# A change to a kernel

A Trainium2 kernel in raw Bass. Each change is traced through the code before it is run; then its result is given, and at the end why.

## The inputs

From the reference program:

~~~python
D_MODEL = 1024
BATCH = 1
SEQ = 256
DEPTH = 2
HEAD_DIM = 64
ROPE_THETA = 500000.0
ROPE_FRAC = 4
EPS = 1e-6
Q_BLOCK = 128
A_WIDTH = D_MODEL // 2
A_GROUPS = 4
A_GDIM = A_WIDTH // A_GROUPS
A_CHUNK = 128
B_HEADS = 8
B_QK_DIM = 32
B_V_DIM = 2 * B_QK_DIM
B_WIDTH = B_HEADS * B_V_DIM
C_WIDTH = D_MODEL // 2
C_KERNEL = 31
D_HEADS = 8
D_KV_GROUPS = 2
D_WIDTH = D_HEADS * HEAD_DIM
CMP_BLOCK = 32
CMP_STRIDE = 16
CMP_HIDDEN = 2 * HEAD_DIM
SLC_BLOCK = 64
SLC_TOPK = 16
WINDOW = 512
MEM_TOKENS = 256
M_HEADS = 4
M_WIDTH = M_HEADS * HEAD_DIM
MIX_WIDTH = A_WIDTH + B_WIDTH + M_WIDTH
EVEN_SPLITS = (A_WIDTH, A_WIDTH, A_WIDTH,
               2 * B_HEADS * B_QK_DIM, 2 * B_HEADS * B_QK_DIM, B_WIDTH, B_WIDTH,
               M_WIDTH, M_WIDTH)
ODD_SPLITS = (C_WIDTH, C_WIDTH, C_WIDTH,
              D_WIDTH, 6 * D_KV_GROUPS * HEAD_DIM, 3 * D_HEADS, D_WIDTH,
              M_WIDTH, M_WIDTH)
EVEN_IN = sum(EVEN_SPLITS)
ODD_IN = sum(ODD_SPLITS)
D_RNN = D_MODEL
def setup_inputs(seed=0):
    out = dict(first_inputs(seed))
    for name, value in second_inputs(seed + 1).items():
        if name != "x":
            out[name + "_2"] = value
    return out
def setup_inputs(seed=0):
    import zlib
    import numpy as np
    out = dict(_drawn_inputs(seed))
    spreads = {}
    factors = {'mem_norm': 7.841,
     'l0_a_vnorm': 4.243,
     'l0_b_qnorm': 2.963,
     'l0_b_knorm': 2.703,
     'l0_b_lk1': 2.986,
     'l0_b_lq2': 8.0,
     'l0_b_subln': 3.196,
     'l0_m_qnorm': 8.0,
     'l0_m_knorm': 8.0,
     'l1_c_conv_b': 3.689,
     'l1_c_norm': 3.106,
     'l1_d_qnorm': 7.143,
     'l1_d_knorm': 7.319,
     'l1_d_cmp_pos_k': 8.0,
     'l1_d_cmp_pos_v': 8.0,
     'l1_m_qnorm': 8.0,
     'l1_m_knorm': 8.0,
     'norm_mix_g_2': 2.896,
     'norm_ffn_g_2': 3.319,
     'lru_ba_2': 8.0,
     'lru_bx_2': 5.959,
     'kv_ada_b_2': 6.417,
     'kv_norm_g_2': 8.0,
     'mla_kv_latent_g_2': 8.0,
     'mla_q_latent_g_2': 8.0,
     'final_g_2': 2.812}
    for name, (base, spread) in spreads.items():
        noise = np.random.default_rng([zlib.crc32(name.encode()), seed]).standard_normal(out[name].shape)
        drawn = base * np.exp(spread * noise) if base else spread * noise
        out[name] = __import__('jax').numpy.asarray(drawn.astype(out[name].dtype))
    for name, factor in factors.items():
        out[name] = (out[name] * factor).astype(out[name].dtype)
    return out
~~~

## The kernel

This version passes the check below. Parts that the changes do not touch are left out, as marked.

~~~python
import math
from contextlib import ExitStack
import numpy as np
import concourse.bass as bass
# ... lines 5 to 10 stand in the diff
ACT = mybir.ActivationFunctionType
AX = mybir.AxisListType
P = 128
S = 256
NT = S // P
D = 1024
KD = D // P
EPS = 1e-6
NEG = -1e30
TINY = 1.1754944e-38
B_HEADS, B_DK, B_DV = 8, 32, 64
M_HEADS, HD = 4, 64
D_HEADS, D_GROUPS = 8, 2
A_GROUPS = 4
C_KERNEL, C_BLOCKS = 31, 4
CMP_BLOCK, CMP_STRIDE = 32, 16
N_CMP = (S - CMP_BLOCK) // CMP_STRIDE + 1
MIX = 1280
KMIX = MIX // P
LAM_INIT = 0.8 - 0.6 * math.exp(-0.3)
ROPE_THETA, ROPE_THETA_2 = 500000.0, 10000.0
EVEN_IN, ODD_IN = 4096, 3864
CONV_WIDTH, LRU_HEADS = 4, 4
MLA_HEADS, QK_NOPE, QK_ROPE, V_HEAD = 16, 64, 32, 64
QK = QK_NOPE + QK_ROPE
Q_LORA, KV_LORA = 384, 256
PEER_HEADS, N_KEYS, TOPK = 8, 128, 16
SLOTS = PEER_HEADS * TOPK
TWO_PI = 2.0 * math.pi
EVEN_RANGES = [(0, 1024, "gelu_tanh"), (1024, 1536, "silu"), (1536, 3072, "copy"), (3072, 3584, "silu"),
               (3584, 3840, "copy"), (3840, 4096, "silu")]
ODD_RANGES = [(0, 512, "copy"), (512, 1024, "sigmoid"), (1024, 1536, "silu"), (1536, 2816, "copy"),
              (2816, 2840, "sigmoid"), (2840, 3352, "silu"), (3352, 3608, "copy"), (3608, 3864, "silu")]
FUNCS = {"gelu_tanh": ACT.Gelu_apprx_tanh, "silu": ACT.Silu, "sigmoid": ACT.Sigmoid, "copy": ACT.Copy}
VECTORS = [("mem_norm", 8), ("l0_norm", 8), ("l1_norm", 8), ("l0_a_bs", 4), ("l1_c_conv_w", 124),
           ("l1_c_conv_b", 4), ("norm_mix_g_2", 16), ("norm_ffn_g_2", 16), ("kv_norm_g_2", 8),
           ("lru_conv_w_2", 32), ("lru_conv_b_2", 8), ("lru_ba_2", 8), ("lru_bx_2", 8),
           ("lru_lambda_2", 8), ("c_2", 8),
           ("ada_b_2", 96), ("kv_ada_b_2", 16)]
def rope_constants():
    pos = np.arange(S, dtype=np.float32)
    end = (np.arange(N_CMP) * CMP_STRIDE + CMP_BLOCK - 1).astype(np.float32)
    out = {}
    for name, p, half in (("rope4", pos, 4), ("rope8", pos, 8), ("ropec", end, 8)):
        inv = (np.float32(ROPE_THETA) ** (-np.arange(half, dtype=np.float32) / half)).astype(np.float32)
        ang = (p[:, None] * inv[None, :]).astype(np.float32)
        out[name] = np.concatenate([np.cos(ang), np.sin(ang)], axis=1).astype(np.float32)
    half = QK_ROPE // 2
    out["freqs"] = (np.float32(ROPE_THETA_2) ** (-np.arange(half, dtype=np.float32) / half)).astype(np.float32)
    return out
class Ordered:
    def __init__(self, own, counts):
        self.own, self.counts, self.eng = own, counts, None
    def on(self, eng):
        self.eng = eng
        return self
    def __call__(self, ins, sem=None, wait=True):
        sem = self.own if sem is None else sem
        ins.then_inc(sem, 1)
        n = self.counts.get(sem.num, 0) + 1
        self.counts[sem.num] = n
        if wait:
            self.eng.wait_ge(sem, n)
        return n
def build(nc, I, out, upto=99):
    ctx = ExitStack()
    counts = {}
    lasting = lambda name: ctx.enter_context(nc.semaphore(name))
    of_stage, cleared = [], []
    def sem(name):
        of_stage.append(nc.alloc_semaphore(name))
        return of_stage[-1]
    class StageBlock:
        def __enter__(self):
            self.block = nc.Block()
            return self.block.__enter__()
        def __exit__(self, *exc):
            self.block.__exit__(*exc)
            for s in cleared:
                nc.release_semaphore(s)
# ... lines 91 to 108 left out
    ident = place("ident", [P, P])
# ... lines 110 to 151 left out
    banks = [nc.alloc_psum_tensor(f"bank{i}", [P, 512], F32) for i in range(8)]
# ... lines 153 to 216 left out
    def acc_bank(g):
        return banks[g % 4]
# ... lines 219 to 242 left out
    class Modulation:
# ... lines 244 to 275 left out
        def turn(self, pe, upto_step):
            while (self.turned + 1) * KD <= upto_step:
# ... lines 278 to 281 left out
                for j in range(4):
                    last = nc.tensor.transpose(banks[4 + n % 2][:, j * P:(j + 1) * P],
                                               mod_acc[:, n % 2, j * P:(j + 1) * P], ident[:, :])
                last.then_inc(mod_turned, 1)
                self.turned += 1
        def reduce(self, f, dve, upto_step):
            while (self.reduced + 1) * KD <= upto_step:
                n = self.reduced
                dve.wait_ge(mod_turned, n + 1)
                f(nc.vector.tensor_reduce(MOD[:, 4 * n:4 * n + 4], banks[4 + n % 2][:, :].rearrange("p (a b) -> p a b", a=4),
# ... lines 292 to 308 left out
        before = lambda j: m0 + sum(plan[:max(j, 0)])
# ... lines 310 to 502 left out
    def norm_transpose(src, dst, jobs, width=D):
# ... lines 504 to 512 left out
        with StageBlock() as block:
            @block.scalar
            def _(act):
# ... lines 516 to 523 left out
                for k in range(1, K, 2):
                    act.wait_ge(tr_done, k + 1)
                    got = banks[4 + k % 4][:, 0:S]
# ... lines 527 to 534 left out
            def _(dve):
# ... lines 536 to 541 left out
                for k in range(0, K, 2):
                    dve.wait_ge(tr_done, k + 1)
                    got = banks[4 + k % 4][:, 0:S]
# ... lines 545 to 552 left out
            def _(pe):
                pe.wait_ge(xn_dve, 1)
                pe.wait_ge(xn_act, 1)
                for k in range(K):
# ... lines 557 to 559 left out
                    for t in range(NT):
                        last = nc.tensor.transpose(banks[4 + k % 4][:, t * P:(t + 1) * P],
                                                   xn[:, t, k * P:(k + 1) * P], ident[:, :])
                    last.then_inc(tr_done, 1)
        zone.at = mark
    def transpose_all(pieces, loads=()):
# ... lines 566 to 571 left out
        with StageBlock() as block:
# ... lines 573 to 576 left out
            def _(pe):
                if loads:
                    pe.wait_ge(small_loaded, v0)
                for i, (dst, src) in enumerate(pieces):
# ... lines 581 to 584 left out
                    nc.tensor.transpose(banks[i % 8][0:c, 0:r], src, ident[0:r, 0:r]).then_inc(tr_done, 1)
            def body(eng, who, get):
                f = get.on(eng)
                for i, (dst, src) in enumerate(pieces):
# ... lines 589 to 592 left out
                    if who == "a":
                        ins = nc.scalar.activation(dst, banks[i % 8][0:c, 0:r], ACT.Copy)
                    else:
                        ins = nc.vector.tensor_copy(dst, banks[i % 8][0:c, 0:r])
# ... lines 597 to 628 left out
                d = todo[i - 2][3]
                means = ss[0:p, 0, at[i - 2]]
                eng.wait_ge(dve_order, summed_last[i - 2])
                last = i - 2 == len(todo) - 1
                f(nc.vector.tensor_scalar(means, means, 1.0 / d, EPS, ALU.mult, ALU.add), mean_done if last else None,
                  wait=last)
        eng.wait_ge(dve_order, counts[dve_order.num])
        inverse_root(f, ss[0:p, 0, 0:c], ss[0:p, 1, 0:c], ss[0:p, 2, 0:c], mean_done, root_done, eng)
        scaled = None
        for i in range(len(todo) + 1):
            now = None
            if i < len(todo):
                src, dst, _, d = todo[i]
                G = src.shape[1]
                now = f(nc.vector.tensor_tensor(dst, src, ss[0:p, 1, at[i]].unsqueeze(2).broadcast_to([p, G, d]), ALU.mult),
                        wait=False)
            if i >= 1:
                src, dst, gain, d = todo[i - 1]
                G = src.shape[1]
                if len(gain.shape) == 2:
                    gain = gain[0:p].unsqueeze(1).broadcast_to([p, G, d])
                eng.wait_ge(dve_order, scaled)
                f(nc.vector.tensor_tensor(dst, dst, gain, ALU.mult), wait=i == len(todo))
            scaled = now
    def group_roots(f, eng, ss, todo, mean_done, root_done):
        p, c = todo[0][0].shape[0], sum(src.shape[1] for src, _, _, _ in todo)
        eng.wait_ge(mean_done, 1)
        f(nc.scalar.activation(ss[0:p, 1, 0:c], ss[0:p, 0, 0:c], ACT.Sqrt), root_done)
    def ropes(f, eng, todo, half, tmp):
        before = None
        room = tmp.shape[1] // 2
        used = [0, 0]
        for i in range(len(todo) + 1):
            now = None
            if i < len(todo):
                x, cos, sin = todo[i]
                p, G, _ = x.shape
                assert 4 * G * half <= room
                c = cos.unsqueeze(1).broadcast_to([p, G, half])
                s = sin.unsqueeze(1).broadcast_to([p, G, half])
                o = (i % 2) * room
                v = [tmp[0:p, o + a * G * half:o + (a + 1) * G * half].rearrange("p (g h) -> p g h", h=half) for a in range(4)]
                x1, x2 = x[:, :, 0:half], x[:, :, half:2 * half]
                if i >= 2:
                    eng.wait_ge(dve_order, used[i % 2])
                for out, a, b in ((v[0], x1, c), (v[1], x2, s), (v[2], x1, s), (v[3], x2, c)):
                    products = f(nc.vector.tensor_tensor(out, a, b, ALU.mult), wait=False)
                now = (x1, x2, v, products)
            if before is not None:
                x1, x2, v, products = before
                eng.wait_ge(dve_order, products)
                f(nc.vector.tensor_tensor(x1, v[0], v[1], ALU.subtract), wait=False)
                used[(i - 1) % 2] = f(nc.vector.tensor_tensor(x2, v[2], v[3], ALU.add), wait=i == len(todo))
            before = now
    def attention(units):
        if not stage():
            return
        mark = zone.at
        n = Stage.count
        room = HT[:, :, :]
        s_sb, p_sb = ([room[:, 4 * x + y, :] for y in range(4)] for x in range(2))
        s_bank = [banks[x] for x in (0, 1, 6, 7)]
        pt_sb = [zone("probs_t", [P, NT, P]) for _ in range(2)]
        st = zone("softmax_stats", [P, 8, 4])
        scored, maxed, exped, turned, pt_ready, pv_done, out_done, s_taken = (
            sem(f"att{n}_{x}") for x in ("scored", "maxed", "exped", "turned", "pt_ready", "pv_done", "out_done", "s_taken"))
        N = len(units)
        tiles = lambda u: [(k, min(P, u["nk"] - k * P)) for k in range((u["nk"] + P - 1) // P)]
        with StageBlock() as block:
            @block.tensor
            def _(pe):
                for i in range(N + 4):
                    if i < N:
                        u = units[i]
                        if i >= 4:
                            pe.wait_ge(s_taken, i - 3)
                        nc.tensor.matmul(s_bank[i % 4][:, 0:u["nk"]], u["qT"], u["kT"], start=True, stop=True)\
                            .then_inc(scored, 1)
                    if 3 <= i <= N + 2:
                        j, u = i - 3, units[i - 3]
# ... lines 709 to 714 stand in the diff
                        last.then_inc(turned, 1)
                    if i >= 4:
                        j, u = i - 4, units[i - 4]
                        pe.wait_ge(pt_ready, j + 1)
                        if j >= 2:
                            pe.wait_ge(out_done, j - 1)
                        tl = tiles(u)
                        for k, m in tl:
                            last = nc.tensor.matmul(banks[4 + j % 2][:, 0:u["v"][0].shape[1]], pt_sb[j % 2][0:m, k, :],
                                                    u["v"][k], start=(k == 0), stop=(k == len(tl) - 1))
                        last.then_inc(pv_done, 1)
            @block.scalar
            def _(act):
                f = act_f.on(act)
                for i in range(N + 1):
                    if i < N:
                        u = units[i]
                        act.wait_ge(maxed, i + 1)
                        if i >= 4:
                            act.wait_ge(turned, i - 3)
                        f(nc.scalar.activation(p_sb[i % 4][:, 0:u["nk"]], s_sb[i % 4][:, 0:u["nk"]], ACT.Exp,
                                               bias=st[:, i % 8, 0:1], accum_out=st[:, i % 8, 1:2]), exped, wait=False)
                    if i >= 1:
                        j, u = i - 1, units[i - 1]
                        act.wait_ge(turned, j + 1)
                        if j >= 2:
                            act.wait_ge(pv_done, j - 1)
                        m = min(P, u["nk"])
                        w = len(tiles(u)) * P
                        f(nc.scalar.activation(pt_sb[j % 2][0:m, :, :].rearrange("p a b -> p (a b)")[:, 0:w],
                                               banks[2 + j % 2][0:m, 0:w], ACT.Copy), pt_ready, wait=False)
            @block.vector
            def _(dve):
                f = dve_f.on(dve)
                inverted = {}
                for i in range(N + 5):
                    if i < N:
                        u = units[i]
                        nk = u["nk"]
                        s = s_sb[i % 4][:, 0:nk]
                        dve.wait_ge(scored, i + 1)
                        if i >= 4:
                            dve.wait_ge(exped, i - 3)
                        if u["mask"] is None:
                            ins = nc.vector.tensor_scalar(s, s_bank[i % 4][:, 0:nk], u["scale"], None, ALU.mult)
                        else:
                            ins = nc.vector.scalar_tensor_tensor(s, s_bank[i % 4][:, 0:nk], u["scale"], u["mask"],
                                                                 ALU.mult, ALU.add)
                        f(ins, s_taken, wait=False)
                    if 1 <= i <= N:
                        m, u = i - 1, units[i - 1]
                        dve.wait_ge(s_taken, m + 1)
                        ins = nc.vector.tensor_reduce(st[:, m % 8, 0:1], s_sb[m % 4][:, 0:u["nk"]], AX.X, ALU.max, negate=True)
                        if u["guard"]:
                            low = f(ins, wait=False)
                        else:
                            f(ins, maxed, wait=False)
                    if i >= 3 and i - 3 < N:
                        r, u = i - 3, units[i - 3]
                        dve.wait_ge(exped, r + 1)
                        total, inv = st[:, r % 8, 1:2], st[:, r % 8, 2:3]
                        if u["guard"]:
                            f(nc.vector.tensor_scalar(total, total, TINY, None, ALU.max))
                        new_inverse = f(nc.vector.reciprocal(inv, total), wait=False)
                    else:
                        new_inverse = None
                    if 1 <= i <= N and units[i - 1]["guard"]:
                        neg_max = st[:, (i - 1) % 8, 0:1]
                        dve.wait_ge(dve_order, low)
                        f(nc.vector.tensor_scalar(neg_max, neg_max, 1e29, None, ALU.min), maxed, wait=False)
                    if i >= 4 and i - 4 < N and units[i - 4]["coef"] is not None:
                        c, u = i - 4, units[i - 4]
                        inv = st[:, c % 8, 2:3]
                        dve.wait_ge(dve_order, inverted[c])
                        inverted[c] = f(nc.vector.tensor_tensor(inv, inv, u["coef"], ALU.mult), wait=False)
                    if i >= 5:
                        j, u = i - 5, units[i - 5]
                        dve.wait_ge(dve_order, inverted[j])
                        dve.wait_ge(pv_done, j + 1)
                        inv = st[:, j % 8, 2:3]
                        bank = banks[4 + j % 2][:, 0:u["v"][0].shape[1]]
                        if u["add"]:
                            dve.wait_ge(out_done, j)
                            ins = nc.vector.scalar_tensor_tensor(u["out"], bank, inv, u["out"], ALU.mult, ALU.add)
# ... lines 799 to 856 left out
    def pool_constants(f, pool):
        f(nc.gpsimd.memset(ident[:, :], 0.0))
        f(nc.gpsimd.affine_select(out=ident[:, :], in_=ident[:, :], compare_op=ALU.not_equal, fill=1.0, base=0,
# ... lines 860 to 982 left out
    if Stage.count < upto:
# ... lines 984 to 987 left out
        def a_pe(f, pe):
            pe.wait_ge(wmask, 1)
            for t in range(NT):
                for g in range(A_GROUPS):
                    last = nc.tensor.matmul(banks[t][:, g * P:(g + 1) * P], wst[:, g, :],
                                            P0[:, t, 512 + g * P:512 + (g + 1) * P], start=True, stop=True)
                last.then_inc(z_done, 1)
        def a_dve(f, dve):
            for t in range(NT):
                dve.wait_ge(z_done, t + 1)
                for g in range(A_GROUPS):
                    c = slice(g * P, (g + 1) * P)
                    f(nc.vector.scalar_tensor_tensor(mix[:, t, c], banks[t][:, c], C("l0_a_bs", g),
# ... lines 1001 to 1088 left out
    def glu_and_conv(f, dve, j):
# ... lines 1090 to 1095 left out
        if j == TURN_AT + 1:
            for t in range(NT):
                dve.wait_ge(glu_turned, t + 1)
                f(nc.vector.tensor_copy(CT[:, :, PAD + t * P:PAD + (t + 1) * P],
                                        banks[6 + t][:, :].rearrange("p (b c) -> p b c", b=C_BLOCKS)))
# ... lines 1101 to 1113 left out
    def glu_transposes(pe, j):
        if j == TURN_AT:
            for t in range(NT):
                pe.wait_ge(glu_done, t + 1)
                for b in range(C_BLOCKS):
                    last = nc.tensor.transpose(banks[6 + t][:, b * P:(b + 1) * P], P1[:, t, b * P:(b + 1) * P], ident[:, :])
# ... lines 1120 to 1181 left out
    if Stage.count < upto:
# ... lines 1183 to 1197 left out
        def cmp_pe(f, pe):
# ... lines 1199 to 1201 left out
            for i in range(2):
                w = slots[p % 3][:, i * CMP_K * P:(i + 1) * CMP_K * P].rearrange("p (k h) -> p k h", h=P)
                pe.wait_ge(operand_ready, (i + 1) * CMP_BLOCK)
                for k in range(CMP_K):
                    last = nc.tensor.matmul(banks[4 + i][:, 0:n], w[:, k, :],
# ... lines 1207 to 1216 left out
        def cmp_act(f, act):
            for i in range(2):
                act.wait_ge(acc_ready, g0 + i + 1)
                f(nc.scalar.activation(HID[:, i, :, :].rearrange("p g n -> p (g n)"),
                                       banks[4 + i][:, 0:D_GROUPS * N_CMP], ACT.Silu), acc_free["a"], wait=False)
# ... lines 1222 to 1263 left out
    def gate_row(cols):
# ... lines 1265 to 1271 left out
        with StageBlock() as block:
            @block.vector
            def _(dve):
                f = dve_f.on(dve)
                f(nc.vector.memset(ones[:, :], 1.0))
                f(nc.vector.tensor_tensor(diag[:, :, :], ident[:, :].unsqueeze(1).broadcast_to([P, KD, P]),
                                          cols.unsqueeze(2).broadcast_to([P, KD, P]), ALU.mult), diag_ready)
                for i in range(2):
                    dve.wait_ge(row_ready, i + 1)
                    f(nc.vector.tensor_copy(GROW[:, i * 512:(i + 1) * 512], banks[i][:, :]), wait=False)
            @block.tensor
            def _(pe):
                pe.wait_ge(diag_ready, 1)
                for i in range(2):
                    nc.tensor.matmul(banks[i][:, :], ones[:, :],
# ... lines 1287 to 1397 left out
    def peer(l, q_name, gain, shift, gate_cols):
# ... lines 1399 to 1417 left out
        if stage():
# ... lines 1419 to 1425 left out
            with StageBlock() as block:
# ... lines 1427 to 1432 left out
                def _(pe):
                    for h in range(H):
# ... lines 1435 to 1443 left out
                        if h == 0:
                            pe.wait_ge(small_loaded, keys_loaded)
                            for j in range(2 * H):
                                last = nc.tensor.transpose(banks[4 + j // 4][:, (j % 4) * P:(j % 4 + 1) * P], SK[:, j, :],
                                                           ident[:, :])
# ... lines 1449 to 1455 left out
                        for i in range(2):
                            for t in range(NT):
                                c = (i * NT + t) * P
                                last = nc.tensor.matmul(banks[4 + g % 2][:, c:c + P], QT[:, g % 2, i, t * P:(t + 1) * P],
# ... lines 1460 to 1462 left out
                def _(act):
                    f = act_f.on(act)
                    nc.scalar.activation(HTH[:, :, :], HT[:, :, :], ACT.Copy).then_inc(high, 1)
                    for h in range(H):
# ... lines 1467 to 1471 left out
                        if h == 0:
                            for j in range(4):
                                act.wait_ge(keys_turned, j + 1)
                                nc.scalar.activation(SKT[:, 4 * j:4 * j + 4, :].rearrange("p a b -> p (a b)"),
                                                     banks[4 + j][:, :], ACT.Copy).then_inc(keys_t, 1)
# ... lines 1477 to 1480 left out
                        nc.scalar.activation(SC[:, g % 2, :, :, :].rearrange("p i t n -> p (i t n)"),
                                             banks[4 + g % 2][:, :], ACT.Copy).then_inc(sc_ready, 1)
# ... lines 1483 to 1621 left out
        if stage():
# ... lines 1623 to 1628 left out
            with StageBlock() as block:
# ... lines 1630 to 1652 left out
                def _(pe):
                    def step(n, s):
# ... lines 1655 to 1657 left out
                        for u in range(4):
                            last = nc.tensor.matmul(banks[s][:, u * P:(u + 1) * P], O2[:, s, u, :], O1[:, s, u, :],
# ... lines 1660 to 1667 left out
                def _(act):
# ... lines 1669 to 1674 left out
                    def store(n, s):
                        act.wait_ge(built, n + 1)
                        tok = slice(4 * n, 4 * n + 4) if type(n) is int else bass.ds(4 * n, 4)
                        nc.scalar.activation(G[:, :, tok], banks[s][:, :].rearrange("p (t e) -> p e t", t=4), ACT.Copy)\
# ... lines 1679 to 1701 left out
        if stage():
# ... lines 1703 to 1710 left out
            with StageBlock() as block:
# ... lines 1712 to 1724 left out
                def _(pe):
                    def turn(b, k, lap):
                        pe.wait_ge(u_loaded[k], 16 * lap + 16)
                        for half in range(2):
                            at_least(pe, ut_low, 2 * b - 1 + half)
                            for j in range(4):
                                c = 4 * half + j
                                last = nc.tensor.transpose(banks[half][:, j * P:(j + 1) * P],
                                                           UR[:, k, c * P:(c + 1) * P], ident[:, :])
                            last.then_inc(turned, 1)
                    def act_on(b, k):
                        at_least(pe, gelued, b - 1)
                        pe.wait_ge(ut_low, 2 * b + 2)
                        for n, (u, h) in enumerate(((UTH, HTH), (UTH, HTL), (UTL, HTH))):
                            for j in range(KD):
                                last = nc.tensor.matmul(banks[2 + k][:, 0:S], u[:, k, j, :], h[:, j, :],
                                                        start=(n + j == 0), stop=(n == 2 and j == KD - 1))
                        last.then_inc(acted, 1)
                    def apply(b, k, final):
                        pe.wait_ge(v_low, b + 1)
                        pe.wait_ge(weighted, b + 1)
                        for t in range(NT):
                            for n, (w, v) in enumerate(((WH, VH), (WH, VL), (WL, VH))):
                                for half in range(2):
                                    last = nc.tensor.matmul(banks[4 + 2 * t + half][:, :], w[:, t * P:(t + 1) * P],
# ... lines 1750 to 1753 left out
                    for i in range(4):
                        nc.tensor.matmul(banks[4 + i][:, :], WH[:, 0:P], HTH[:, 0:2, :].rearrange("p a b -> p (a b)"),
# ... lines 1756 to 1791 left out
                def _(act):
                    def split_u(b, s):
                        for half in range(2):
                            act.wait_ge(turned, 2 * b + 1 + half)
                            at_least(act, acted, b - 1)
                            nc.scalar.activation(UTH[:, s, 4 * half:4 * half + 4, :].rearrange("p a b -> p (a b)"),
                                                 banks[half][:, :], ACT.Copy).then_inc(ut_high, 1)
# ... lines 1799 to 1802 left out
                    def gelu(b, s):
                        act.wait_ge(acted, b + 1)
                        at_least(act, weighted, b - 1)
                        nc.scalar.activation(AA[:, s, :], banks[2 + s][:, 0:S], ACT.Gelu).then_inc(gelued, 1)
                    pipeline(act, split_u, split_v, gelu)
                @block.vector
                def _(dve):
# ... lines 1810 to 1812 left out
                    def split_u(b, s):
                        for half in range(2):
# ... lines 1815 to 1817 left out
                            nc.vector.tensor_tensor(UTL[:, s, c, :].rearrange("p a b -> p (a b)"), banks[half][:, :],
# ... lines 1819 to 1842 left out
        with StageBlock() as block:
# ... lines 1844 to 1848 left out
            def _(pe):
                for half in range(2):
                    pe.wait_ge(diag_ready, half + 1)
                    nc.tensor.matmul(banks[half][:, :], ones[:, :],
# ... lines 1853 to 1855 left out
            def _(act):
                for half in range(2):
                    act.wait_ge(row_ready, half + 1)
                    nc.scalar.activation(GROW[:, half * 512:(half + 1) * 512], banks[half][:, :], ACT.Copy)\
                        .then_inc(row_stored, 1)
            @block.vector
            def _(dve):
                f = dve_f.on(dve)
                f(nc.vector.memset(ones[:, :], 1.0))
                for half in range(2):
                    c = slice(4 * half, 4 * half + 4)
                    f(nc.vector.tensor_tensor(diag[:, c, :], ident[:, :].unsqueeze(1).broadcast_to([P, 4, P]),
                                              gate_cols[:, c].unsqueeze(2).broadcast_to([P, 4, P]), ALU.mult),
                      diag_ready, wait=False)
                for half in range(2):
# ... lines 1871 to 1874 left out
                    for t in range(NT):
                        f(nc.vector.tensor_tensor(gated_sum[:, t, :], banks[4 + 2 * t + half][:, :], GROW[:, c], ALU.mult),
# ... lines 1877 to 2035 left out
~~~

## The check

Each version is built for the chip and then run in the instruction-level simulator with its race detector on. The run must end, and the outputs must be finite and agree with the reference within bounds. A version can fail by a data race, a semaphore race, a deadlock, NaN or inf, wrong values, a read of memory that it has not written, or a refusal by the build. The simulator fills memory that was never written with NaN and refuses most reads of bytes that still belong to an earlier tile.

## Change 1, to the kernel above

~~~diff
--- before.py
+++ after.py
@@ -5,6 +5,7 @@
 from concourse import mybir
 F32 = mybir.dt.float32
 F32R = mybir.dt.float32r
+BF16 = mybir.dt.bfloat16
 I32 = mybir.dt.int32
 U32 = mybir.dt.uint32
 ALU = mybir.AluOpType
@@ -709,6 +710,8 @@
                         pe.wait_ge(exped, j + 1)
                         if j >= 2:
                             pe.wait_ge(pt_ready, j - 1)
+                        filled = ident[:, :].bitcast(BF16)
+                        nc.tensor.matmul(banks[2 + j % 2][:, S:2 * S], filled[:, 0:P], filled[:, 0:2 * P], start=True, stop=True)
                         for k, m in tiles(u):
                             last = nc.tensor.transpose(banks[2 + j % 2][0:m, k * P:(k + 1) * P],
                                                        p_sb[j % 4][:, k * P:k * P + m], ident[:, :])
~~~

### Trace

1. Hunks.
- Hunk 1 adds the name `BF16`. No buffer is touched.
- Hunk 2, in the PE body of `attention`, adds one matmul per unit j before the transposes. It reads `ident` viewed as bf16, writes `banks[2 + j % 2][:, S:2 * S]` (columns 256 to 511), and has `start=True, stop=True`. It carries no semaphore increment.

2. Operand shapes. `ident = place("ident", [P, P])` serves as the identity for transposes of fp32 data. As fp32 a row is 128 × 4 = 512 bytes, and the bf16 view has 256 columns. `filled[:, 0:P]` is [128, 128] stationary and `filled[:, 0:2 * P]` is [128, 256] moving. The output is [128, 256] fp32, which equals the slice 256:512 of a `[P, 512]` bank. It stays in one bank, bytes 1024 to 2047. Both operands are bf16 in SBUF and the output is fp32 in PSUM, a legal matmul form. The definition of `place` is left out.

3. Values. `pool_constants` writes all of `ident` with `memset(ident[:, :], 0.0)` and then `fill=1.0`. The word 0x3F800000 splits into bf16 0x0000 and 0x3F80, that is 0 and 1.0. Every product is finite. The PE already reads `ident` in earlier stages, so the bytes are written before this read.

4. Do the new columns overlap the transposes? The transposes write `banks[2 + j % 2][0:m, k * P:(k + 1) * P]`. `pt_sb` is `[P, NT, P]` with NT = 2, so k is at most 1 and the columns end at 255. The ScalarE copy reads `[0:m, 0:w]` with w at most 256. The new bytes are disjoint from both, and nothing in `attention` reads them.

5. Bank conflict with ScalarE? The Trainium skill, "PSUM — Partial Sum Buffer", states that two engines on one bank and quadrant collide even at disjoint columns, so the whole bank needs ordering. The ScalarE copy of unit j waits `turned >= j + 1` and increments `pt_ready` on itself, giving j + 1 on completion.
- j = 0 (i = 3): bank 2, wait `exped >= 1`. No copy of bank 2 has started, since copy 0 needs `turned >= 1`.
- j = 1: bank 3, with copy 0 possibly running on bank 2, a different bank.
- j = 2: bank 2, after `pe.wait_ge(pt_ready, 1)`, so copy 0 has completed.
- j = 7: bank 3, after `pt_ready >= 6`, so copy 5, the last reader of bank 3, is complete.
- j = N − 1: `pt_ready >= N − 2` covers copy N − 3.
The matmul stands after this wait, so the write-after-read side is closed.

6. Can the matmul of unit j still be writing when copy j starts? It has no increment of its own; `last.then_inc(turned, 1)` sits on the last transpose. The Trainium skill, "TensorE: Matmul & The Clock Gate", states that matmuls start and end in program order, that one increment on the last is sound, and that a transpose is a matmul. So `turned >= j + 1` implies the new matmul has finished.

7. Other users of banks 2 and 3 in this stage: scores use banks 0, 1, 6, 7 and the value products use banks 4, 5. VectorE reads only those in the printed lines. No third engine meets the new write.

8. Written-bits. `start=True` clears the bits of the whole bank on all four quadrants and keeps the data. The transposes follow it, and each overwrites its columns. No accumulation group is open in banks 2 or 3; the open groups of `matmul(banks[4 + j % 2]...)` are in other banks. For a unit with nk = 15, m = 15 and the copy reads only `[0:15, 0:128]`, freshly written.

9. Neighbours on the PE. Before it come the score matmul into `s_bank[i % 4]` and the waits; after it come the transposes into the same bank. The new matmul and the transposes use 128-partition operands, so no separate row tiles are involved. No semaphore count changes, so no wait gains or loses an increment, and no cycle appears.

10. Across stages. Columns 256:512 of banks 2 and 3 are overwritten. The printed later users start with `start=True` or use columns 0:S (`banks[2 + k][:, 0:S]`). `acc_bank` also maps to banks 2 and 3; its users and the end of the exit of `StageBlock` are left out. The last new write is covered by `turned >= N`, which ScalarE awaits within the stage.

11. Weighing. The printed lines show no fault: shapes fit, values are finite and the result is never read. The riskiest access is the PE write into a bank that ScalarE reads. It is closed behind by `pe.wait_ge(pt_ready, j - 1)` and ahead by `last.then_inc(turned, 1)`. A small risk remains in how the build treats the bf16 view. The version is expected to pass.

Verdict before the run: it passes the check (chance of passing: 88 in 100).

### Result

The version passed the check. It also gave the right result on a Trainium2 chip.

## Why change 1 passed

A near version failed with a data race:

~~~text
PsumBankConflict: PSUM bank conflict (core 0): Activation READ(bank2) and the earlier PE WRITE(bank2) both use PSUM bank 2, partitions 0-31, and nothing orders them: the earlier instruction is PE instruction #593 and engine Activation is only synchronized with PE instructions through #592.
Prior Instruction I-2434 :  PE Matmult out=[dt.float32@bank2_set+256:[[512, 128], [1, 256]]] in=[dt.bfloat16@ident_52_set:[[256, 128], [1, 256]], dt.bfloat16@ident_52_set:[[256, 128], [1, 128]]] start_tensor_calc=True stop_tensor_calc=True tile_size=(128, 128) tile_position=(0, 0) 
[cut]
~~~

From that version to this one:

~~~diff
--- before.py
+++ after.py
@@ -711,10 +711,10 @@
                         if j >= 2:
                             pe.wait_ge(pt_ready, j - 1)
+                        filled = ident[:, :].bitcast(BF16)
+                        nc.tensor.matmul(banks[2 + j % 2][:, S:2 * S], filled[:, 0:P], filled[:, 0:2 * P], start=True, stop=True)
                         for k, m in tiles(u):
                             last = nc.tensor.transpose(banks[2 + j % 2][0:m, k * P:(k + 1) * P],
                                                        p_sb[j % 4][:, k * P:k * P + m], ident[:, :])
                         last.then_inc(turned, 1)
-                        filled = ident[:, :].bitcast(BF16)
-                        nc.tensor.matmul(banks[2 + j % 2][:, S:2 * S], filled[:, 0:P], filled[:, 0:2 * P], start=True, stop=True)
                     if i >= 4:
                         j, u = i - 4, units[i - 4]
~~~

The exposed place is the new PE write into `banks[2 + j % 2]`, which ScalarE reads in the `pt_sb` copy. The Trainium skill, "PSUM — Partial Sum Buffer", states that two engines on one bank and quadrant collide even at disjoint columns, so columns 256 to 511 need ordering although nothing reads them.

Two lines give that order. `pe.wait_ge(pt_ready, j - 1)` holds the matmul until copy j − 2, the bank's last reader, is complete. `last.then_inc(turned, 1)` comes after the matmul, and matmuls end in program order, as step 6 cites. So `act.wait_ge(turned, j + 1)` covers it.

In the near version the matmul stood after `last.then_inc(turned, 1)`. The message names it: I-2434, `bank2_set+256` with 256 columns and bf16 `ident` operands, PE instruction #593. Activation was synchronized only through #592, likely the last transpose, which carries `turned`. The reading instruction is cut from the message and is likely the `pt_sb` copy. By the bank rule above, such an overlap in time raises a collision error on trn2; no chip run of the near version is shown.

The trace in hindsight. Steps 5 and 6 decided it: the bank is ordered behind by `pt_ready` and ahead by `turned`, and the near version broke exactly the order of step 6. Step 2 took `ident` as fp32 with `place` left out; the message's bf16 row of 256 elements confirms it. Step 8's nk = 15 was a guess from `N_CMP`, since the units are not printed. Steps 7 and 10 rested partly on left-out lines: the end of the VectorE body, the users of `acc_bank`, the range of `s` and the `start` flag of the `banks[s]` matmuls in `peer`, and the end of the exit of `StageBlock`. The pass and the right chip result settle those doubts and step 11's doubt about the bf16 view.

To carry over. When a matmul is added into a PSUM bank that another engine reads, even at unread columns, check that it stands after the wait that frees the bank and before the PE instruction whose increment releases the reader.
